# A change to a kernel

A Trainium2 kernel in raw Bass. Each change is traced through the code before it is run; then its result is given, and at the end why.

## The inputs

From the reference program:

~~~python
D_MODEL = 1024
BATCH = 1
SEQ = 256
DEPTH = 4
CHUNK = 64
Q_BLOCK = 128
N_MIXERS = 3
RMS_EPS = 1e-6
NEG_INF = -1e30
SB_HEADS = 16
SB_HEAD_DIM = 64
MLA_HEADS = 16
MLA_NOPE = 64
MLA_ROPE = 32
MLA_V = 64
MLA_Q_RANK = 384
MLA_KV_RANK = 256
ROPE_THETA = 10000.0
SWA_Q_HEADS = 16
SWA_KV_HEADS = 4
SWA_HEAD_DIM = 64
SWA_WINDOW = 128
SWA_WINDOW_CHUNKS = SWA_WINDOW // CHUNK
SWA_KEYS = SWA_WINDOW_CHUNKS * CHUNK
REL_BUCKETS = 32
REL_MAX_DIST = 128
FFN_HIDDEN = -(-8 * D_MODEL // (3 * 256)) * 256
N_SB = (DEPTH + 2) // 3
N_MLA = (DEPTH + 1) // 3
N_SWA = DEPTH // 3
kernel_name = 'interleaved_stickbreak_mla_swa_sink_trunk'
_drawn_inputs = setup_inputs
def setup_inputs(seed: int = 0) -> dict:
    key = jax.random.key(seed)
    ks = iter(jax.random.split(key, 32))
    def w(shape, fan_in):
        return jax.random.normal(next(ks), shape, jnp.float32) * fan_in ** -0.5
    def gain(shape):
        return 1.0 + 0.02 * jax.random.normal(next(ks), shape, jnp.float32)
    def small(shape, s=0.02):
        return s * jax.random.normal(next(ks), shape, jnp.float32)
    D = D_MODEL
    swa_qkv_w = (SWA_Q_HEADS + 2 * SWA_KV_HEADS) * SWA_HEAD_DIM
    return {
        'x': jax.random.normal(next(ks), (BATCH, SEQ, D), jnp.float32),
        'attn_norm': gain((DEPTH, D)),
        'ffn_norm': gain((DEPTH, D)),
        'final_norm': gain((D,)),
        'rel_bias': small((REL_BUCKETS, SWA_Q_HEADS), 0.5),
        'sb_w_qkv': w((N_SB, D, 3 * SB_HEADS * SB_HEAD_DIM), D),
        'sb_w_o': w((N_SB, SB_HEADS * SB_HEAD_DIM, D), SB_HEADS * SB_HEAD_DIM),
        'mla_w_down': w((N_MLA, D, MLA_Q_RANK + MLA_KV_RANK + MLA_ROPE), D),
        'mla_q_norm': gain((N_MLA, MLA_Q_RANK)),
        'mla_kv_norm': gain((N_MLA, MLA_KV_RANK)),
        'mla_w_uq': w((N_MLA, MLA_Q_RANK, MLA_HEADS * (MLA_NOPE + MLA_ROPE)), MLA_Q_RANK),
        'mla_w_ukv': w((N_MLA, MLA_KV_RANK, MLA_HEADS * (MLA_NOPE + MLA_V)), MLA_KV_RANK),
        'mla_w_o': w((N_MLA, MLA_HEADS * MLA_V, D), MLA_HEADS * MLA_V),
        'swa_w_qkv': w((N_SWA, D, swa_qkv_w), D),
        'swa_b_qkv': small((N_SWA, swa_qkv_w)),
        'swa_sinks': small((N_SWA, SWA_Q_HEADS), 0.5),
        'swa_w_o': w((N_SWA, SWA_Q_HEADS * SWA_HEAD_DIM, D), SWA_Q_HEADS * SWA_HEAD_DIM),
        'swa_b_o': small((N_SWA, D)),
        'ffn_w_gate': w((DEPTH, D, FFN_HIDDEN), D),
        'ffn_w_up': w((DEPTH, D, FFN_HIDDEN), D),
        'ffn_w_down': w((DEPTH, FFN_HIDDEN, D), FFN_HIDDEN),
    }
def setup_inputs(seed=0):
    import zlib
    import numpy as np
    out = dict(_drawn_inputs(seed))
    spreads = {}
    factors = {'final_norm': 9.047,
     'mla_q_norm': 8.0,
     'mla_kv_norm': 8.0,
     'swa_b_qkv': 21.956,
     'swa_sinks': 64.0,
     'swa_b_o': 22.312,
     'rel_bias': 6.766}
    for name, (base, spread) in spreads.items():
        noise = np.random.default_rng([zlib.crc32(name.encode()), seed]).standard_normal(out[name].shape)
        drawn = base * np.exp(spread * noise) if base else spread * noise
        out[name] = __import__('jax').numpy.asarray(drawn.astype(out[name].dtype))
    for name, factor in factors.items():
        out[name] = (out[name] * factor).astype(out[name].dtype)
    return out
~~~

## The kernel

This version passes the check below. Parts that the changes do not touch are left out, as marked.

~~~python
import math
from collections import namedtuple
from contextlib import ExitStack
import numpy as np
import concourse.bass as bass
from concourse import mybir
FP32 = mybir.dt.float32
FP32R = mybir.dt.float32r
BF16 = mybir.dt.bfloat16
ALU = mybir.AluOpType
ACT = mybir.ActivationFunctionType
AX_X = mybir.AxisListType.X
P = 128
D = 1024
SEQ = 256
DEPTH = 4
CHUNK = 64
HEADS = 16
HD = 64
KT = D // P
PAIRS = KT // 2
PAIRS_OF_HEADS = HEADS // 2
FFN = -(-8 * D // (3 * 256)) * 256
FFN_CHUNKS = FFN // 256
FFN_T = FFN // P
# ... lines 26 to 29 left out
SB_SCALE = HD ** -0.5
MLA_SCALE = (HD + ROPE) ** -0.5
SWA_SCALE = HD ** -0.5
# ... lines 33 to 41 left out
GATE_BANKS, UP_BANKS, DOWN_BANKS, OUT_LAST_BANK = (0, 2), (4, 6), (2, 3), 3
# ... lines 43 to 54 left out
PIECES = [(u, c * UNIT // n, (c + 1) * UNIT // n) for u, n in enumerate((4, 4, 2)) for c in range(n)]
SHARED = 8 * HEADS * SEQ + 8 * D + 20 * SEQ
# ... lines 57 to 74 left out
def trunk(nc, w, x_in, consts, gains, bv, rel_rows, rel_scratch, out):
    ctx = ExitStack()
    with ctx:
# ... lines 78 to 82 left out
        w_hi = [sb(f"w_hi{i}", [P, UNIT], FP32R) for i in range(SPLIT_SLOTS)]
        w_lo = [sb(f"w_lo{i}", [P, UNIT], FP32R) for i in range(SPLIT_SLOTS)]
        x = sb("x", [P, KT, SEQ])
        x_split = sb("x_split", [P, KT, 2, SEQ], FP32R)
        x_hi, x_lo = x_split[:, :, 0, :], x_split[:, :, 1, :]
        shared = -(-nc.sbuf_base // 32) * 32
        sb("shared", [P, SHARED // 4])
        def placed(name, shape, dt, at):
            return nc.alloc_sbuf_tensor_at(name, shape, dt, offset=shared + at)
# ... lines 92 to 99 stand in the diff
        soft_at = -(-nc.sbuf_base // 32) * 32
        sb("soft", [P, 2, 768])
        soft_split = nc.alloc_sbuf_tensor_at("soft_split", [P, 2, 768], FP32R, offset=soft_at)
        turned = nc.alloc_sbuf_tensor_at("turned", [P, 2, 768], FP32, offset=soft_at)
        neg_sums = sb("neg_sums", [P, 2 * P], FP32R)
        neg_tri, neg_one = neg_sums[:, 0:P], neg_sums[:, P:2 * P]
        scratch = sb("scratch", [P, 6 * 512])
        table = sb("table", [P, C_TABLE])
        vec = sb("vec", [P, G_WIDTH])
# ... lines 109 to 112 left out
        ident_b = sb("ident_b", [P, P], BF16)
# ... lines 114 to 116 left out
        ss = sb("ss", [P, 2, SEQ])
# ... lines 118 to 126 left out
        bank = [two_banks[i // 2][:, 512 * (i % 2):512 * (i % 2) + 512] for i in range(8)]
# ... lines 128 to 132 left out
        lat_hi, lat_lo = o_hi, o_lo
# ... lines 134 to 151 left out
        def both(t):
            return t.unsqueeze(1).to_broadcast([P, 2, SEQ])
        def out_pair(j):
            return x[:, 2 * j:2 * j + 2, :]
        late_squares = (ss[:, 1, :], rope_k[:, :])
        last_squares = scratch[:, 5 * 512:5 * 512 + SEQ]
        def own(h):
            return slice(HD * h, HD * h + HD)
        def others(h):
            return own(1 - h)
        def head_blocks(v):
            return v.rearrange("p (h b q) -> p h b q", h=2, b=2)
        def window_q(r):
            return q_all[:, 2 * r:2 * r + 2, :].rearrange("p a s -> p (a s)").rearrange(
# ... lines 166 to 168 left out
        def window_weights(g):
            return q_all[:, 8 + 2 * (g % 4):10 + 2 * (g % 4), :].rearrange("p a s -> p (a s)")
# ... lines 171 to 191 left out
        cast_done = sem("cast_done")
        lut_summed = sem("lut_summed")
        lut_copied = sem("lut_copied")
        lut_stored = sem("lut_stored")
        rel_loaded = sem("rel_loaded")
        squared = sem("squared")
        two_squared = sem("two_squared")
        scaled = sem("scaled")
        out_ready = sem("out_ready")
        out_stored = sem("out_stored")
        def signals(tag, names):
            return namedtuple(f"Signals_{tag}", names)(*(sem(f"{n}_{tag}") for n in names.split()))
# ... lines 204 to 215 stand in the diff
            return w_hi[slot][:, t * n:(t + 1) * n], w_lo[slot][:, t * n:(t + 1) * n]
        block = ctx.enter_context(nc.Block())
        @block.sync
        def _(sp):
            def piece(i):
                u, first, last = PIECES[i]
                sp.dma_start(raw[u][:, first:last], w[u, :, first:last]).then_inc(piece_loaded[i], 16)
            sp.dma_start(x[:, 0:4, :], x_in[:, 0:4, :]).then_inc(x_loaded[0], 16)
# ... lines 224 to 240 left out
        def _(pool):
# ... lines 242 to 246 left out
            def masks():
                pool.wait_ge(one_loaded, 16)
                pool.tensor_copy(ident_b[:, :], ident).then_inc(cast_done, 1)
                pool.wait_ge(masks_loaded, 16)
                pool.tensor_copy(mask_b[:, :], scratch[:, 0:MASKS]).then_inc(cast_done, 1)
            def model_squares(n):
                tiles = KT if n < NORMS - 1 else KT - 1
                for k in range(tiles):
                    if n % 2 and k >= 6:
                        pool.wait_ge(two_squared, n // 2 * 2 + k - 5)
                        dst = sq_sum if k == 6 else ss[:, 0, :]
# ... lines 258 to 260 left out
                        else:
                            ins.then_inc(norm.ss, 1)
# ... lines 263 to 265 left out
                    elif n < NORMS - 1:
                        pool.wait_ge(norm.lo, 8 * n + (KT if n % 2 and k >= 4 else k + 1))
                    else:
                        pool.wait_ge(norm.x_new, 8 * (n - 1) + k + 1)
                    dst = sq_sum if k == 0 else sq
                    step(pool.tensor_tensor(dst[:, :], x[:, k, :], x[:, k, :], ALU.mult))
                    if k == tiles - 1:
                        pool.tensor_tensor(ss[:, 0, :], sq_sum[:, :], sq[:, :], ALU.add).then_inc(norm.ss, 1)
                    elif k:
                        step(pool.tensor_tensor(sq_sum[:, :], sq_sum[:, :], sq[:, :], ALU.add))
                    if n == NORMS - 1:
                        pool.tensor_scalar(x[:, k, :], x[:, k, :], gain(n, k), 1.0, ALU.mult,
                                           ALU.mult).then_inc(scaled, 1)
            def ffn_products(i):
                f, past = ffn, FFN_CHUNKS * i
                for c in range(FFN_CHUNKS):
                    gate, value = ffn_buf(c, 1), ffn_buf(c, 2)
                    pool.wait_ge(f.silu, past + c + 1)
                    pool.tensor_tensor(gate, gate, both(rstd[:, 0:SEQ]), ALU.mult).then_inc(f.scaled, 1)
                    pool.wait_ge(f.scaled, past + c + 1)
                    pool.wait_ge(f.u_new, past + c + 1)
                    pool.tensor_tensor(value, gate, value, ALU.mult).then_inc(f.hid, 1)
            def latent_squares():
                c = latent
                m = mixer[1]
                pool.wait_ge(norm.rstd, 2 + 1)
                pool.tensor_tensor(rope_k[:, :], rstd[:, 0:SEQ], table[:, C_KROPE:C_KROPE + SEQ],
                                   ALU.mult).then_inc(m.rope_tab, 1)
                for count, (half, tiles) in enumerate(((1, range(KV_TILE, KV_TILE + KVR_T)),
                                                       (0, range(Q_TILE, Q_TILE + QR_T)))):
                    for k in tiles:
                        pool.wait_ge(c.c_new, k // 2 + 1)
                        dst = sq_sum if k == tiles[0] else sq
                        step(pool.tensor_tensor(dst[:, 0:SEQ], lat[:, k, :], lat[:, k, :], ALU.mult))
                        if k == tiles[-1]:
                            pool.tensor_tensor(ss[:, half, :], sq_sum[:, 0:SEQ], sq[:, 0:SEQ],
                                               ALU.add).then_inc(c.ss, 1)
                            pool.wait_ge(c.ss, count + 1)
                        elif k > tiles[0]:
                            step(pool.tensor_tensor(sq_sum[:, 0:SEQ], sq_sum[:, 0:SEQ], sq[:, 0:SEQ], ALU.add))
            def mla_products():
                m = mixer[1]
                for p in range(PAIRS_OF_HEADS):
                    pool.wait_ge(m.inv_new, p + 1)
                    pr, s = mla_weights(p), small[:, p % 4, :]
                    for a in range(2):
# ... lines 312 to 328 stand in the diff
                    pool.wait_ge(m.r_new, g + 1)
                    pr = buf(g % 4, 512).rearrange("p (c s) -> p c s", c=4)
                    r = small[:, g % 4, 12:16].unsqueeze(2).to_broadcast([P, 4, P])
                    pool.tensor_tensor(pr, pr, r, ALU.mult).then_inc(m.p_new, 1)
            def relative_bias():
                pool.wait_ge(lut_copied, 1)
                rows = rel_lut[:, :].unsqueeze(1).to_broadcast([16, CHUNK, 192])
                pool.dma_start(rel_scratch, rows).then_inc(lut_stored, 16)
                pool.wait_ge(lut_stored, 16)
                for a in range(2):
                    src = bass.AP(rel_scratch.tensor, a * CHUNK * 192 + CHUNK - 1,
                                  [[191, CHUNK], [2 * CHUNK * 192, GROUPS], [1, P]])
                    pool.dma_start(rel_bias[HD * a:HD * a + HD, :, :], src).then_inc(rel_loaded, 16)
            for i in range(DEPTH):
# ... lines 343 to 350 stand in the diff
                    latent_squares()
                    mla_products()
                elif i == 2:
                    swa_products()
                model_squares(2 * i + 1)
                ffn_products(i)
            model_squares(NORMS - 1)
        @block.scalar
        def _(act):
# ... lines 360 to 364 left out
            def split(u):
# ... lines 366 to 370 left out
                act.activation(w_hi[slot][:, :], raw[slot][:, :], ACT.Copy).then_inc(hi_done, 1)
            def split_piece(i):
                u, first, last = PIECES[i]
                act.wait_ge(piece_loaded[i], 16)
                act.activation(w_hi[u][:, first:last], raw[u][:, first:last],
                               ACT.Copy).then_inc(hi_done if last == UNIT else piece_hi, 1)
            def norm_hi(n, k):
                if n:
                    act.wait_ge(norm.x_new, 8 * (n - 1) + k + 1)
                act.activation(x_hi[:, k, :], x[:, k, :], ACT.Identity, scale=gain(n, k)).then_inc(norm.hi, 1)
            def first_guess(s, count, first, last):
                act.wait_ge(s.ms, count)
                t = step(act.activation(guess[:, first:last], ms[:, first:last], ACT.Ln))
                act.wait_ge(act_step, t)
                act.activation(guess[:, first:last], guess[:, first:last], ACT.Exp, scale=-0.5).then_inc(s.guess, 1)
# ... lines 386 to 395 left out
            def value_half(m, b_used, n, half):
                act.wait_ge(unit_used, b_used)
                act.wait_ge(norm.rstd, n + 1)
                for t in range(2):
                    act.activation(v_all[:, t, 512 * half:512 * half + 512], bank[SB_V_BANKS[half][t]][:, :],
                                   ACT.Identity, scale=rstd[:, SEQ + t:SEQ + t + 1]).then_inc(m.v_new, 1)
            def stick_breaking(i):
                m, b, n = mixer[i], MIXER_BASE[i], 2 * i
                split(b + 3)
                first_guess(norm, n + 1, 0, SEQ + TOKEN_SUMS[n])
                split(b + 4)
                value_half(m, b + 2, n, 0)
                split(b + 5)
                value_half(m, b + 4, n, 1)
# ... lines 410 to 418 stand in the diff
                    act.wait_ge(one_loaded, 16)
                    act.activation(neg_sums[:, :], table[:, C_NEGTRI:C_NEGTRI + 2 * P], ACT.Copy).then_inc(neg_tri_done, 1)
                def soft(p):
                    e, z = buf(0, 768), two_banks[p % 2][:, 0:768]
                    act.wait_ge(m.z, p + 1)
                    t = step(act.activation(e, z, ACT.Abs))
                    act.wait_ge(act_step, t)
                    t = step(act.activation(e, e, ACT.Exp, scale=-1.0))
                    act.wait_ge(act_step, t)
                    act.activation(e, e, ACT.Ln, bias=1.0).then_inc(m.ln, 1)
                def weights(p):
                    act.wait_ge(m.sums, p + 1)
                    act.activation(buf(2, 768), two_banks[p % 2][:, 0:768], ACT.Exp).then_inc(m.att, 1)
                def out_hi(p):
                    act.wait_ge(m.av, p + 1)
                    act.activation(o_hi[:, p, :], bank[6 + p % 2][:, 0:SEQ], ACT.Copy).then_inc(m.o_hi, 1)
                for p in range(KT):
# ... lines 436 to 438 left out
                    if p < KT - 1:
                        split(b + 8 + p)
                        qk_hi(p + 1)
# ... lines 442 to 444 left out
            def latent_attention(i):
                m, b, n, c = mixer[i], MIXER_BASE[i], 2 * i, latent
# ... lines 447 to 451 left out
                first_guess(norm, n + 1, 0, SEQ + TOKEN_SUMS[n])
# ... lines 453 to 459 left out
                act.activation(k_all[HD:P, 0, :], bank[0][HD:P, 0:SEQ], ACT.Copy).then_inc(m.krope_new, 1)
                act.wait_ge(m.krope_new, 1)
                act.dma_start(k_all[HD:P, 1:HEADS, :],
                              k_all[HD:P, 0:1, :].to_broadcast([HD, HEADS - 1, SEQ])).then_inc(m.kfill, 16)
                split(b + 5)
                def value_part(t, half):
# ... lines 466 to 469 left out
                    act.activation(v_all[:, t, 512 * half:512 * half + 512], bank[MLA_V_BANKS[2 * t + half]][:, :],
                                   ACT.Identity, scale=rstd_c[:, 512 + t:513 + t]).then_inc(m.v_new, 1)
# ... lines 472 to 479 left out
                def exps(p):
# ... lines 481 to 484 left out
                    for late, keys in enumerate((slice(0, P), slice(P, 384))):
                        for a in range(2):
                            act.activation(pr[:, a, keys], lg[:, a, keys], ACT.Exp,
                                           bias=s[:, 4 + 2 * late + a:5 + 2 * late + a],
                                           scale=MLA_SCALE).then_inc(m.exp_new, 1)
                def copy_pt(p):
                    act.wait_ge(m.pt, p + 1)
                    if p >= 2:
                        act.wait_ge(m.av, p - 1)
                    act.activation(mla_turned(p), two_banks[3][:, :].rearrange("p (a s) -> p a s", a=2)[:, :, 0:384],
                                   ACT.Copy).then_inc(m.pt_new, 1)
                def out_hi(p):
                    act.wait_ge(m.av, p + 1)
                    act.activation(o_hi[:, p, :], mla_out(p)[:, 0:SEQ], ACT.Copy).then_inc(m.o_hi, 1)
# ... lines 499 to 512 left out
            def window_attention(i):
                m, b, n = mixer[i], MIXER_BASE[i], 2 * i
                def biased(t):
                    for a in range(2):
                        act.wait_ge(m.q_tmp, t + 1)
                        tile = (8 + a) if t == 0 else 2 * (t - 1) + a
                        dst = k_all[:, a, :].rearrange("p (c s) -> p c s", c=4) if t == 0 else window_q(t - 1)[:, :, a, :]
                        src = buf(4 + t % 2, 512)[:, a * SEQ:(a + 1) * SEQ].rearrange("p (c s) -> p c s", c=4)
                        act.activation(dst, src, ACT.Identity,
# ... lines 522 to 532 left out
                def copy_pt(g):
                    act.wait_ge(m.pt, g + 1)
                    if g >= 4:
                        act.wait_ge(m.av, g - 3)
                    pt, to = bank[6 + g % 2], window_weights(g)
                    act.activation(to[0:HD, 0:P], pt[0:HD, 0:P], ACT.Copy).then_inc(m.pt_new, 1)
                    act.activation(to[:, P:512], pt[:, P:512], ACT.Copy).then_inc(m.pt_new, 1)
                def out_hi(r):
                    act.wait_ge(m.av, 2 * r + 2)
                    act.activation(o_hi[:, 2 * r:2 * r + 2, :], pair(r), ACT.Copy).then_inc(m.o_hi, 1)
                split(b + 3)
                first_guess(norm, n + 1, 0, SEQ + TOKEN_SUMS[n])
# ... lines 545 to 575 left out
            def swiglu(i):
                f, b, n, past = ffn, FFN_BASE[i], 2 * i + 1, FFN_CHUNKS * i
                def gate_half(c):
# ... lines 579 to 581 left out
                    act.activation(ffn_buf(c, 0), halves(GATE_BANKS[c % 2], 1), ACT.Copy).then_inc(f.g_part, 1)
                def up_half(c):
# ... lines 584 to 586 left out
                    act.activation(ffn_buf(c, 2), halves(UP_BANKS[c % 2], 1), ACT.Copy).then_inc(f.u_part, 1)
# ... lines 588 to 592 left out
                def hid_hi_part(c):
                    act.wait_ge(f.hid, past + c + 1)
                    act.activation(hid_split[:, 2 * c:2 * c + 2, 0, :], ffn_buf(c, 2), ACT.Copy).then_inc(f.hi, 1)
                for c in range(FFN_CHUNKS):
                    gate_half(c)
                    if c == 0:
# ... lines 599 to 601 left out
                        first_guess(norm, n + 1, 0, SEQ + TOKEN_SUMS[n])
# ... lines 603 to 614 left out
                for _, is_split, e in DOWN_EVENTS:
                    if is_split:
                        split(b + DOWN_UNIT + e + SPLIT_SLOTS)
                    elif i < DEPTH - 1:
                        norm_hi(n + 1, e)
                    elif e == KT - 1:
                        act.wait_ge(norm.x_new, 8 * n + KT)
# ... lines 622 to 643 left out
            first_guess(norm, NORMS, 0, SEQ)
        @block.vector
        def _(dve):
# ... lines 647 to 651 left out
            def split(u):
# ... lines 653 to 656 left out
                dve.tensor_tensor(w_lo[slot][:, :], raw[slot][:, :], w_hi[slot][:, :].bitcast(FP32),
                                  ALU.subtract).then_inc(lo_done, 1)
            def split_quarter(u, q):
# ... lines 660 to 662 left out
                ins = dve.tensor_tensor(w_lo[slot][:, cols], raw[slot][:, cols], w_hi[slot][:, cols].bitcast(FP32),
                                        ALU.subtract)
                if q == 3:
                    ins.then_inc(lo_done, 1)
            def split_piece(i):
                u, first, last = PIECES[i]
# ... lines 669 to 672 left out
                dve.tensor_tensor(w_lo[u][:, first:last], raw[u][:, first:last],
                                  w_hi[u][:, first:last].bitcast(FP32),
                                  ALU.subtract).then_inc(lo_done if last == UNIT else piece_lo, 1)
            def norm_lo(n, k):
                dve.wait_ge(norm.hi, 8 * n + k + 1)
                dve.scalar_tensor_tensor(x_lo[:, k, :], x[:, k, :], gain(n, k), x_hi[:, k, :].bitcast(FP32),
                                         ALU.mult, ALU.subtract).then_inc(norm.lo, 1)
            def refine(s, count, first, last, dst):
                dve.wait_ge(s.guess, count)
                g, v, r = guess[:, first:last], ms[:, first:last], dst[:, first:last]
                step(dve.tensor_tensor(r, g, g, ALU.mult))
                step(dve.scalar_tensor_tensor(r, r, -0.5, v, ALU.mult, ALU.mult))
                dve.scalar_tensor_tensor(r, r, 1.5, g, ALU.add, ALU.mult).then_inc(s.rstd, 1)
                dve.wait_ge(s.rstd, count)
            def mean_square(n):
                width = SEQ + TOKEN_SUMS[n]
                dve.wait_ge(norm.sums, n + 1)
                dve.tensor_scalar(ms[:, 0:width], bank[6][:, 0:width], 1.0 / D, EPS, ALU.mult,
                                  ALU.add).then_inc(norm.ms, 1)
            def model_rstd(n):
                mean_square(n)
                refine(norm, n + 1, 0, SEQ + TOKEN_SUMS[n], rstd)
            R = rstd[:, 0:SEQ]
            def out_projection(i):
                u, n = FFN_BASE[i] - 4, 2 * i + 1
                def add(t):
                    if t == 6:
                        dve.wait_ge(norm.six, i + 1)
                    else:
                        dve.wait_ge(unit_used, u + t // 2 + 1)
                    src = bank[OUT_LAST_BANK][:, 0:SEQ] if t == 7 else pair(4 + t // 2 % 2)[:, t % 2, :]
                    if i == 2:
                        dve.scalar_tensor_tensor(x[:, t, :], src, vec[:, G_BO + t:G_BO + t + 1], x[:, t, :], ALU.add,
                                                 ALU.add).then_inc(norm.x_new, 1)
                    else:
                        dve.tensor_tensor(x[:, t, :], src, x[:, t, :], ALU.add).then_inc(norm.x_new, 1)
# ... lines 709 to 726 left out
            def out_lo(m, dst, src, hi):
                dve.tensor_tensor(dst, src, hi.bitcast(FP32), ALU.subtract).then_inc(m.o_lo, 1)
            def stick_breaking(i):
                m, b, n = mixer[i], MIXER_BASE[i], 2 * i
                mean_square(n)
                split(b + 3)
                refine(norm, n + 1, 0, SEQ + TOKEN_SUMS[n], rstd)
                for u in range(b + 4, b + 7):
                    split(u)
# ... lines 736 to 753 stand in the diff
                    dve.wait_ge(lut_summed, 1)
                    dve.tensor_copy(rel_lut[:, :], bank[7][0:16, 0:192]).then_inc(lut_copied, 1)
                for p in range(KT):
                    split(b + 7 + p)
                    dve.wait_ge(m.ln, p + 1)
                    for dst in (sp_hi, buf(1, 768)):
                        dve.scalar_tensor_tensor(dst, two_banks[p % 2][:, 0:768], 0.0, buf(0, 768),
                                                 ALU.max, ALU.add).then_inc(m.softplus, 1)
                    if p < KT - 1:
                        qk(p + 1)
                    dve.wait_ge(m.softplus, 2 * p + 2)
                    dve.tensor_tensor(sp_lo, buf(1, 768), sp_hi.bitcast(FP32), ALU.subtract).then_inc(m.sp_lo, 1)
                    if p < KT - 1:
                        qk_low(p + 1)
                    if p > 0:
                        dve.wait_ge(m.o_hi, p)
                        out_lo(m, o_lo[:, p - 1, :], bank[6 + (p - 1) % 2][:, 0:SEQ], o_hi[:, p - 1, :])
                dve.wait_ge(m.o_hi, KT)
                out_lo(m, o_lo[:, KT - 1, :], bank[6 + (KT - 1) % 2][:, 0:SEQ], o_hi[:, KT - 1, :])
                out_projection(i)
            def latent_attention(i):
                m, b, n, c = mixer[i], MIXER_BASE[i], 2 * i, latent
                def latent_lo(k, count):
                    dve.wait_ge(c.hi, count)
                    dve.scalar_tensor_tensor(lat_lo[:, k, :], lat[:, k, :], vec[:, G_CQ + k:G_CQ + k + 1],
                                             lat_hi[:, k, :].bitcast(FP32), ALU.mult, ALU.subtract).then_inc(c.lo, 1)
# ... lines 780 to 782 left out
                dve.tensor_tensor(lat[:, 0:2, :], pair(4), both(R), ALU.mult).then_inc(c.c_new, 1)
                dve.tensor_tensor(lat[:, Q_TILE, :], bank[5][:, SEQ:512], R, ALU.mult).then_inc(c.c_new, 1)
                dve.wait_ge(m.rope_tab, 1)
                dve.tensor_tensor(lat[:, ROT_TILE, :], bank[5][:, 0:SEQ], rope_k[:, :], ALU.mult).then_inc(m.rot_in, 1)
# ... lines 787 to 789 left out
                dve.wait_ge(c.sums, 1)
                dve.tensor_scalar(ms[:, SEQ:514], bank[7][:, 0:258], 1.0 / KV_RANK, EPS, ALU.mult,
                                  ALU.add).then_inc(c.ms, 1)
                dve.wait_ge(unit_used, b + 3)
                dve.tensor_tensor(lat[:, 4:6, :], pair(3), both(R), ALU.mult).then_inc(c.c_new, 1)
# ... lines 795 to 798 left out
                def keys(r):
# ... lines 800 to 803 left out
                    for half in range(2):
                        src = pair(4 + r)[HD * half:HD * half + HD, :, :]
                        f = rstd_c[HD * half:HD * half + HD, SEQ:512].unsqueeze(1).to_broadcast([HD, 2, SEQ])
                        dve.tensor_tensor(k_all[0:HD, 4 * r + half:4 * r + half + 3:2, :], src, f,
                                          ALU.mult).then_inc(m.k_new, 1)
                def queries(r):
# ... lines 810 to 813 left out
                    dve.tensor_tensor(q_all[:, 2 * r:2 * r + 2, :], pair(MLA_Q_BANKS[r]), both(rope_q[:, :]),
                                      ALU.mult).then_inc(m.q_new, 1)
                dve.wait_ge(c.sums, 2)
                dve.tensor_scalar(ms[:, 0:SEQ], bank[1][:, 0:SEQ], 1.0 / Q_RANK, EPS, ALU.mult,
# ... lines 818 to 821 left out
                dve.tensor_tensor(rope_q[:, :], rstd_c[:, 0:SEQ], table[:, C_QROPE:C_QROPE + SEQ],
                                  ALU.mult).then_inc(m.rope_tab, 1)
# ... lines 824 to 829 left out
                def maxima(p):
# ... lines 831 to 839 left out
                    dve.tensor_scalar(s[:, 4:8], s[:, 0:4], -MLA_SCALE, None, ALU.mult).then_inc(m.max_new, 1)
                def sums(p):
# ... lines 842 to 850 left out
                def lo(p):
                    dve.wait_ge(m.o_hi, p + 1)
                    out_lo(m, o_lo[:, p, :], mla_out(p)[:, 0:SEQ], o_hi[:, p, :])
# ... lines 854 to 857 left out
                sums(0)
# ... lines 859 to 861 left out
                sums(1)
                maxima(2)
                for p in range(PAIRS_OF_HEADS):
                    maxima(p + 3)
                    sums(p + 2)
# ... lines 867 to 876 left out
            def window_attention(i):
                m, b, n = mixer[i], MIXER_BASE[i], 2 * i
                def over_rms(t):
# ... lines 880 to 882 left out
                    dve.tensor_tensor(buf(4 + t % 2, 512).rearrange("p (a s) -> p a s", a=2), pair(SWA_BANKS[t]),
                                      both(R), ALU.mult).then_inc(m.q_tmp, 1)
                def windows():
                    dve.wait_ge(bv_loaded, 16)
                    for t in range(3):
# ... lines 888 to 892 left out
                        dve.scalar_tensor_tensor(dst, bank[t][:, 0:256], rstd[:, SEQ + t:SEQ + t + 1], bv_rows[:, :],
                                                 ALU.mult, ALU.add).then_inc(m.v_new, 1)
                def scores(g):
# ... lines 896 to 903 left out
                    bias = rel_bias[:, g, :].unsqueeze(1).to_broadcast([P, 4, P])
                    dve.scalar_tensor_tensor(sc, swa_scores(g)[:, :].rearrange("p (c s) -> p c s", c=4),
                                             SWA_SCALE, bias, ALU.mult, ALU.add).then_inc(m.s_new, 1)
# ... lines 907 to 909 left out
                    dve.tensor_scalar(s[:, 4:8], s[:, 0:4], vec[:, G_SINK + g:G_SINK + g + 1], -1.0, ALU.max,
                                      ALU.mult).then_inc(m.m_new, 1)
# ... lines 912 to 921 left out
                def lo(r):
                    dve.wait_ge(m.o_hi, r + 1)
                    out_lo(m, o_lo[:, 2 * r:2 * r + 2, :], pair(r), o_hi[:, 2 * r:2 * r + 2, :])
# ... lines 925 to 958 left out
            def swiglu(i):
# ... lines 960 to 964 left out
                def gate_scaled(c):
                    dve.wait_ge(f.g_free, past + c + 1)
                    dve.tensor_tensor(ffn_buf(c, 0), ffn_buf(c, 0), both(R), ALU.mult).then_inc(f.g_new, 1)
# ... lines 968 to 971 left out
                def hid_lo_part(c):
                    dve.wait_ge(f.hi, past + c + 1)
                    dve.tensor_tensor(hid_split[:, 2 * c:2 * c + 2, 1, :], ffn_buf(c, 2),
                                      hid_split[:, 2 * c:2 * c + 2, 0, :].bitcast(FP32), ALU.subtract).then_inc(f.lo, 1)
                for c in range(FFN_CHUNKS):
                    gate_sum(c)
                    if c == 0:
# ... lines 979 to 982 left out
                        refine(norm, n + 1, 0, SEQ + TOKEN_SUMS[n], rstd)
# ... lines 984 to 993 left out
                def add(t):
# ... lines 995 to 1000 left out
                    dve.tensor_tensor(x[:, t, :], halves[:, 0, :], x[:, t, :], ALU.add).then_inc(norm.x_new, 1)
# ... lines 1002 to 1008 left out
            dve.memset(k_all[:, 0:2, :], 0.0).then_inc(zeros_set, 1)
# ... lines 1010 to 1025 left out
            for j in range(PAIRS):
                dve.tensor_tensor(out_pair(j), out_pair(j), both(R), ALU.mult).then_inc(out_ready, 1)
        @block.tensor
        def _(pe):
            pe.wait_ge(zeros_set, 1)
            for _ in range(WARM_UP):
                pe.matmul(bank[7][:, 0:SEQ], k_all[:, 0, 0:P], k_all[:, 1, :], start=True, stop=True)
            def moving_weights(dst, wt, xt, first, last):
                (wh, wl), (xh, xl) = wt, xt
                for n, (a, v) in enumerate(((xh, wh), (xl, wh), (xh, wl))):
                    ins = pe.matmul(dst, a, v, start=first and n == 0, stop=last and n == 2, skip_group_check=True)
                return ins
            def product(dst, wt, xs, first, last):
                (wh, wl), xh, xl = wt, xs[:, 0, :], xs[:, 1, :]
                pe.matmul(dst, wh, xh, start=first, stop=False, skip_group_check=True)
                pe.matmul(dst, wh, xl, start=False, stop=False, skip_group_check=True)
                return pe.matmul(dst, wl, xh, start=False, stop=last, skip_group_check=True)
            def high_halves(b, wt, xs, first):
                return pe.matmul(pair(b), wt[0], xs, start=first, stop=False, skip_group_check=True)
            def low_half(b, wt, xs, last):
                return pe.matmul(pair(b)[:, 1, :], wt[1], xs[:, 0, :], start=False, stop=last, skip_group_check=True)
# ... lines 1047 to 1060 left out
            def model_sums(n):
                if n == 0:
                    pe.wait_ge(one_loaded, 16)
                pe.wait_ge(norm.ss, n + 1)
                last = pe.matmul(bank[6][:, 0:SEQ], ones, ss[:, 0, :], start=True, stop=n < NORMS - 1)
# ... lines 1066 to 1068 left out
                for t, first in enumerate((0, P, CHUNK)[:TOKEN_SUMS[n]]):
                    last = pe.matmul(bank[6][:, SEQ + t:SEQ + t + 1], ss[:, 0, first:first + P], ones[:, 0:1],
                                     start=True, stop=True)
                last.then_inc(norm.sums, 1)
            def o_tile(k):
                return o_split[:, k, :, :]
            def out_part(i, j, tiles):
# ... lines 1076 to 1078 left out
                part(u, 4 + j, o_tile, tiles, mixer[i].o_lo, lambda k: k // per_count + 1)
            def out_rest(i):
                done, u = 16 * i, FFN_BASE[i] - 2
                pe.wait_ge(norm.x_new, done + 2)
                two_tiles(u, 4, o_tile)
                pe.wait_ge(lo_done, u + 2)
                pe.wait_ge(norm.x_new, done + 4)
                for k in range(KT):
                    last = product(bank[5][:, 0:SEQ], w_tile((u + 1) % 3, k), o_tile(k), k == 0, k == KT - 1)
                last.then_inc(norm.six, 1)
# ... lines 1089 to 1092 left out
            def head_rows(h):
                return slice(HD * (h % 2), HD * (h % 2) + HD)
            def weighted_values(h, dst, first, second):
                cols = slice(HD * h, HD * h + HD)
                pe.matmul(dst[head_rows(h), 0:SEQ], v_all[:, 0, cols], first, start=True, stop=False,
                          skip_group_check=True)
                return pe.matmul(dst[head_rows(h), P:SEQ], v_all[:, 1, cols], second, start=False, stop=True,
                                 skip_group_check=True)
            def stick_breaking(i):
                m, b, n = mixer[i], MIXER_BASE[i], 2 * i
                for half in range(2):
                    for kq in range(2):
# ... lines 1105 to 1107 left out
                        for k in range(4):
                            kk = 4 * kq + k
# ... lines 1110 to 1114 left out
                            if half == 0:
                                pe.wait_ge(norm.lo, 8 * n + kk + 1)
                            for t in range(2):
                                xt = tuple(v[:, kk, t * P:(t + 1) * P] for v in (x_hi, x_lo))
                                last = moving_weights(bank[SB_V_BANKS[half][t]][:, :], w_tile(u % 3, k, 512), xt, kk == 0,
                                                        kk == KT - 1)
                        last.then_inc(unit_used, 1)
                        if half == 0 and kq == 1:
                            model_sums(n)
                def qk(p, tiles=range(KT)):
                    if tiles[0] == 0:
                        if p >= 2:
                            pe.wait_ge(m.qk_new, 2 * p - 2)
                        pe.wait_ge(lo_done, b + 4 + p + 1)
                    part(b + 4 + p, 4 + p % 2, x_tile, tiles)
# ... lines 1130 to 1155 stand in the diff
                    if i == p == 0:
                        pe.wait_ge(neg_tri_done, 1)
                    for low, done, count in ((0, m.softplus, 2 * p + 2), (1, m.sp_lo, p + 1)):
                        pe.wait_ge(done, count)
                        sp = soft_split[:, low, :]
                        pe.matmul(early, neg_tri, sp[:, 0:512], start=False, stop=False, skip_group_check=True)
                        pe.matmul(late, neg_tri, sp[:, 512:768], start=False, stop=low == 1, skip_group_check=True)
                        last = pe.matmul(head_blocks(early)[:, :, 1, :], neg_one, sp[:, 512:768], start=False,
                                         stop=low == 1, skip_group_check=True)
                    last.then_inc(m.sums, 1)
                def values(p):
                    if p >= 2:
                        pe.wait_ge(m.o_lo, p - 1)
                    pe.wait_ge(m.att, p + 1)
# ... lines 1170 to 1173 left out
                    last.then_inc(m.av, 1)
                pe.wait_ge(m.v_new, 2)
                qk(0)
                if i == 0:
                    pe.wait_ge(rel_in_loaded, 16)
                    pe.wait_ge(table_loaded, 16)
                    pe.wait_ge(cast_done, 2)
# ... lines 1181 to 1183 left out
                for p in range(KT):
                    if p == 1:
                        pe.wait_ge(m.v_new, 4)
# ... lines 1187 to 1193 left out
                    elif p == KT - 2:
# ... lines 1195 to 1205 left out
            def latent_attention(i):
                m, b, n, c = mixer[i], MIXER_BASE[i], 2 * i, latent
                for t in range(3):
                    two_tiles(b + t, MLA_DOWN_BANKS[t], x_tile, norm.lo if t == 0 else None, 8 * n)
# ... lines 1210 to 1213 left out
                def latent_sums(half, b_, tokens):
                    pe.matmul(bank[b_][:, 0:SEQ], ones, ss[:, half, :], start=True, stop=True)
                    return [pe.matmul(bank[b_][:, SEQ + t:SEQ + t + 1], ss[:, half, t * P:(t + 1) * P],
# ... lines 1217 to 1219 left out
                pe.wait_ge(c.ss, 1)
                latent_sums(1, 7, (0, 1)).then_inc(c.sums, 1)
# ... lines 1222 to 1235 left out
                for t in range(2):
                    for half in range(2):
# ... lines 1238 to 1244 left out
                        if t == half == 0:
                            pe.wait_ge(c.ss, 2)
                            pe.matmul(bank[1][:, 0:SEQ], ones, ss[:, 0, :], start=True, stop=True).then_inc(c.sums, 1)
                def queries(r):
                    if r < 4:
                        pe.wait_ge(m.v_new, r + 1)
                    elif r == 6:
# ... lines 1252 to 1254 left out
                    for t in range(2 * r * QR_T, 2 * (r + 1) * QR_T):
# ... lines 1256 to 1264 left out
                        elif a and k == QR_T - 1:
                            last.then_inc(m.q_part, 1)
                def logits(p):
# ... lines 1268 to 1275 left out
                    for a in range(2):
                        h, z = 2 * p + a, mla_scores(p)[:, a, :]
                        for first in (CHUNK, SEQ + CHUNK):
                            pe.matmul(z[:, first:first + CHUNK], ident_b[:, :], mla_mask[:, first:first + CHUNK],
                                      start=first == CHUNK, stop=False, skip_group_check=True)
                        pe.matmul(z[:, 0:P], q_all[:, h, 0:P], k_all[:, h, 0:P], start=False, stop=False,
                                  skip_group_check=True)
                        last = pe.matmul(z[:, P:384], q_all[:, h, P:SEQ], k_all[:, h, :], start=False, stop=True,
                                         skip_group_check=True)
# ... lines 1285 to 1296 left out
                def values(p):
                    if p >= 2:
                        pe.wait_ge(m.o_lo, p - 1)
                    elif p >= 0:
# ... lines 1301 to 1304 left out
                    for first, cols in ((0, slice(0, SEQ)), (P, slice(SEQ, 384))):
                        for a in range(2):
                            h = 2 * p + a
                            last = pe.matmul(mla_out(p)[head_rows(h), first:SEQ],
                                             v_all[:, first // P, HD * h:HD * h + HD], mla_turned(p)[:, a, cols],
                                             start=first == 0, stop=first > 0, skip_group_check=True)
                    last.then_inc(m.av, 1)
# ... lines 1312 to 1319 left out
                for p in range(PAIRS_OF_HEADS):
# ... lines 1321 to 1328 left out
                    elif p == 6:
                        out_part(i, 1, range(0, 4))
                    elif p == 7:
# ... lines 1332 to 1338 left out
            def window_attention(i):
                m, b, n = mixer[i], MIXER_BASE[i], 2 * i
                two_tiles(b, SWA_BANKS[0], x_tile, norm.lo, 8 * n)
# ... lines 1342 to 1369 left out
                def transposes(g):
# ... lines 1371 to 1373 left out
                    elif g == 0:
                        pe.wait_ge(norm.ms, n + 1)
# ... lines 1376 to 1380 left out
                def values(r):
# ... lines 1382 to 1384 left out
                    for c in range(4):
                        for h in range(2):
# ... lines 1387 to 1394 left out
                            if c == 3:
                                last.then_inc(m.av, 1)
# ... lines 1397 to 1408 left out
                pe.wait_ge(m.v_new, 3)
# ... lines 1410 to 1433 left out
            def swiglu(i):
                f, b, n, past = ffn, FFN_BASE[i], 2 * i + 1, FFN_CHUNKS * i
                def two_halves(u, first_bank, runs, new):
                    pe.wait_ge(lo_done, u + 1)
                    for run in runs:
                        for k in run:
                            if new:
                                pe.wait_ge(norm.lo, 8 * n + k + 1)
# ... lines 1442 to 1449 left out
                for c in range(FFN_CHUNKS):
# ... lines 1451 to 1455 left out
                    elif c == 1:
                        pe.wait_ge(norm.ms, n + 1)
                    two_halves(b + 2 * c + 1, UP_BANKS[c % 2], (range(KT),), False)
                pe.wait_ge(f.g_free, past + FFN_CHUNKS - 1)
                for t in range(KT):
                    if t >= 2:
                        pe.wait_ge(norm.x_new, 8 * n + t - 1)
                    first = t * FFN_T
# ... lines 1464 to 1600 left out
~~~

## The check

Each version is built for the chip and then run in the instruction-level simulator with its race detector on. The run must end, and the outputs must be finite and agree with the reference within bounds. A version can fail by a data race, a semaphore race, a deadlock, NaN or inf, wrong values, a read of memory that it has not written, or a refusal by the build. The simulator fills memory that was never written with NaN and refuses most reads of bytes that still belong to an earlier tile. The race detector takes semaphore waits and drains, with what follows from them, as order. Queue order serves between TensorE's matmuls and transposes, except in the row-tile case below; on another engine it does not order a compute instruction's write after an earlier compute instruction's read, whatever the distance. It also counts as data races, when nothing orders them, two engines on one PSUM bank and 32-partition quadrant, reads included; two matmuls from different row tiles of one tiling mode into one bank and quadrant; and two Pool instructions in which different Q7 cores both read or both write the same 16 partitions, the cores being counted from each operand's start partition. A wait on an engine's compute instruction covers its earlier compute instructions. Most reads of SBUF or PSUM bytes last written under another tensor's name are refused, padding included.

## Change 1, to the kernel above

~~~diff
--- before.py
+++ after.py
@@ -92,8 +92,8 @@
         q_all = placed("q_all", [P, HEADS, SEQ], FP32, 0)
         k_all = placed("k_all", [P, HEADS, SEQ], FP32, 4 * HEADS * SEQ)
         v_all = placed("v_all", [P, 2, D], FP32, 8 * HEADS * SEQ)
-        q_split = placed("q_split", [P, 2, 2, SEQ], FP32R, 4 * KT * SEQ)
-        k_split = placed("k_split", [P, 2, SEQ], FP32R, 4 * HEADS * SEQ + 4 * KT * SEQ)
+        qk_both = placed("qk_both", [P, 2, SEQ], FP32, 0)
+        qk_split = placed("qk_split", [P, 2, 2, SEQ], FP32R, 4 * KT * SEQ)
         hid_split = placed("hid_split", [P, FFN_T, 2, SEQ], FP32R, 0)
         o_split = sb("o_split", [P, KT, 2, SEQ], FP32R)
         o_hi, o_lo = o_split[:, :, 0, :], o_split[:, :, 1, :]
@@ -204,12 +204,12 @@
         norm = signals("norm", "six x_new hi lo ss sums ms guess rstd")
         latent = signals("lat", "c_new hi lo ss sums ms guess rstd")
         mixer = [
-            signals("m0", "v_new qk_new q_zero k_hi q_hi k_lo q_lo z ln softplus sp_lo sums att av o_hi o_lo"),
+            signals("m0", "v_new qk_new qk_hi qk_lo z ln softplus sp_lo sums att av o_hi o_lo"),
             signals("m1", "q_part q_new rope_tab rot_in krope_sum krope_new kfill k_part k_new v_part v_new logits max_new "
                           "exp_new sum_new inv_new p_new pt pt_new av o_hi o_lo"),
             signals("m2", "q_tmp q_new v_new v_part logits s_new s_max m_new exp_new sink_new r_new p_new pt pt_new av "
                           "o_hi o_lo"),
-            signals("m3", "v_new qk_new q_zero k_hi q_hi k_lo q_lo z ln softplus sp_lo sums att av o_hi o_lo"),
+            signals("m3", "v_new qk_new qk_hi qk_lo z ln softplus sp_lo sums att av o_hi o_lo"),
         ]
         ffn = signals("ffn", "g_part g_free g_new u_part u_new silu scaled hid hi lo acc")
         def w_tile(slot, t, n=P):
@@ -312,17 +312,6 @@
                         for late, keys in enumerate((slice(0, P), slice(P, 384))):
                             pool.tensor_scalar(pr[:, a, keys], pr[:, a, keys], s[:, 12 + 2 * late + a:13 + 2 * late + a],
                                                1.0, ALU.mult, ALU.mult).then_inc(m.p_new, 1)
-            def query_zeros(i):
-                if i:
-                    pool.wait_ge(norm.x_new, 16 * i)
-                pool.wait_ge(norm.ss, 2 * i + 1)
-                if i == 0:
-                    pool.wait_ge(cast_done, 2)
-                for h in range(2):
-                    if h:
-                        pool.wait_ge(mixer[i].q_zero, 1)
-                    pool.memset(q_split[others(h), :, h, :].bitcast(FP32), 0.0).then_inc(mixer[i].q_zero, 1)
-                pool.wait_ge(mixer[i].q_zero, 2)
             def swa_products():
                 m = mixer[2]
                 for g in range(GROUPS):
@@ -343,8 +332,6 @@
                 model_squares(2 * i)
                 if i == 0:
                     masks()
-                if i % 3 == 0:
-                    query_zeros(i)
                 if i == 0:
                     relative_bias()
                 if i == 1:
@@ -410,9 +397,7 @@
                 split(b + 6)
                 def qk_hi(p):
                     act.wait_ge(m.qk_new, 2 * p + 2)
-                    act.activation(k_split[:, 0, :], k_all[:, p, :], ACT.Copy).then_inc(m.k_hi, 1)
-                    for h in range(2):
-                        act.activation(q_split[own(h), 0, h, :], q_all[own(h), p, :], ACT.Copy).then_inc(m.q_hi, 1)
+                    act.activation(qk_split[:, 0, :, :], qk_both[:, :, :], ACT.Copy).then_inc(m.qk_hi, 1)
                 qk_hi(0)
                 split(b + 7)
                 if i == 0:
@@ -736,18 +721,14 @@
                 def qk(p):
                     dve.wait_ge(unit_used, b + 5 + p)
                     src = bank[4 + p % 2]
-                    dve.scalar_tensor_tensor(q_all[:, p, :], src[:, 0:SEQ], SB_SCALE, R, ALU.mult,
+                    dve.scalar_tensor_tensor(qk_both[:, 0, :], src[:, 0:SEQ], SB_SCALE, R, ALU.mult,
                                              ALU.mult).then_inc(m.qk_new, 1)
-                    dve.tensor_tensor(k_all[:, p, :], src[:, SEQ:512], R, ALU.mult).then_inc(m.qk_new, 1)
+                    dve.tensor_tensor(qk_both[:, 1, :], src[:, SEQ:512], R, ALU.mult).then_inc(m.qk_new, 1)
                 sp_hi, sp_lo = soft_split[:, 0, :], soft_split[:, 1, :]
                 def qk_low(p):
-                    dve.wait_ge(m.k_hi, p + 1)
-                    dve.tensor_tensor(k_split[:, 1, :], k_all[:, p, :], k_split[:, 0, :].bitcast(FP32),
-                                      ALU.subtract).then_inc(m.k_lo, 1)
-                    for h in range(2):
-                        dve.wait_ge(m.q_hi, 2 * p + h + 1)
-                        dve.tensor_tensor(q_split[own(h), 1, h, :], q_all[own(h), p, :],
-                                          q_split[own(h), 0, h, :].bitcast(FP32), ALU.subtract).then_inc(m.q_lo, 1)
+                    dve.wait_ge(m.qk_hi, p + 1)
+                    dve.tensor_tensor(qk_split[:, 1, :, :], qk_both[:, :, :], qk_split[:, 0, :, :].bitcast(FP32),
+                                      ALU.subtract).then_inc(m.qk_lo, 1)
                 qk(0)
                 qk_low(0)
                 if i == 0:
@@ -1130,26 +1111,28 @@
                 def score_banks(p):
                     return bank[2 * (p % 2)], bank[2 * (p % 2) + 1][:, 0:SEQ]
                 def logits(p):
-                    early, late = score_banks(p)
+                    early, late = bank[2 * (p % 2)], bank[2 * (p % 2) + 1]
                     mask = head_blocks(mask_b[:, 0:512])[:, :, 0, :]
                     pe.matmul(head_blocks(early)[:, :, 0, :], ident_b[:, :], mask, start=True, stop=False,
                               skip_group_check=True)
-                    pe.matmul(late, ident_b[:, :], mask, start=True, stop=False, skip_group_check=True)
-                    if p == 0:
-                        pe.wait_ge(m.q_zero, 2)
+                    pe.matmul(late[:, 0:SEQ], ident_b[:, :], mask, start=True, stop=False, skip_group_check=True)
+                    def early_keys(h, key_low, query_low):
+                        return pe.matmul(early[:, SEQ * h:SEQ * h + SEQ], qk_split[own(h), key_low, 1, 0:P],
+                                         qk_split[own(h), query_low, 0, :], start=False, stop=query_low == 1,
+                                         skip_group_check=True)
+                    def late_keys(h, key_low, query_low):
+                        twice = qk_split[own(h), query_low, 0, P:SEQ].unsqueeze(1).to_broadcast([HD, 2, P])
+                        spots = late[:, :].rearrange("p (d h q) -> p d h q", d=2, h=2)[:, :, h, :]
+                        return pe.matmul(spots, qk_split[own(h), key_low, 1, P:SEQ], twice, start=False,
+                                         stop=query_low == 1, skip_group_check=True)
+                    pe.wait_ge(m.qk_hi, p + 1)
                     for key_low, query_low in ((0, 0), (1, 0), (0, 1)):
-                        if query_low:
-                            pe.wait_ge(m.q_lo, 2 * p + 2)
-                        elif key_low:
-                            pe.wait_ge(m.k_lo, p + 1)
-                        else:
-                            pe.wait_ge(m.q_hi, 2 * p + 2)
-                            pe.wait_ge(m.k_hi, p + 1)
-                        kk, qq = k_split[:, key_low, :], q_split[:, query_low, :, :]
-                        pe.matmul(early, kk[:, 0:P], qq.rearrange("p h s -> p (h s)"), start=False, stop=query_low == 1,
-                                  skip_group_check=True)
-                        last = pe.matmul(late, kk[:, P:SEQ], qq[:, :, P:SEQ], start=False, stop=query_low == 1,
-                                         skip_group_check=True)
+                        if key_low:
+                            pe.wait_ge(m.qk_lo, p + 1)
+                        early_keys(0, key_low, query_low)
+                        late_keys(1, key_low, query_low)
+                        early_keys(1, key_low, query_low)
+                        last = late_keys(0, key_low, query_low)
                     last.then_inc(m.z, 1)
                 def keep_sums(p):
                     early, late = score_banks(p)
~~~

### Trace

1. The hunks in order.
- Placement: `q_split` and `k_split` go; `qk_both` [P, 2, SEQ] FP32 comes at offset 0, `qk_split` [P, 2, 2, SEQ] FP32R at `4 * KT * SEQ`.
- Signals of m0 and m3: `q_zero k_hi q_hi k_lo q_lo` become `qk_hi qk_lo`.
- Pool: `query_zeros` and its call are removed.
- ScalarE `qk_hi`: one Copy of `qk_both` into `qk_split[:, 0]`.
- VectorE `qk` writes `qk_both[:, 0]` and `[:, 1]` for every p; `qk_low` is one subtract into `qk_split[:, 1]`.
- TensorE `logits`: `late` is now the whole bank; two K=128 matmuls per term become four K=64 matmuls on `own(h)`, in the order early 0, late 1, early 1, late 0.

2. Placement in bytes. `qk_both` covers 0 to 2·256·4 = 2048, over `q_all[:, 0:2]`. `qk_split` starts at 4·8·256 = 8192 and holds 2·2·256·4 = 4096 bytes, to 12288: the range the old `q_split` had, over `q_all[:, 8:12]`. No growth, and the two do not overlap. Does anything read them under a foreign name? `qk(p)` writes both halves of `qk_both` on 128 partitions, and `qk_hi` reads after `act.wait_ge(m.qk_new, 2 * p + 2)`. `qk_split[:, 0]` and `[:, 1]` are each written whole before the waits on `qk_hi` and `qk_lo`. In layer 2, `window_weights(g)` uses `q_all[:, 8:16]`, and `copy_pt` skips `to[HD:P, 0:P]`; the lines that read it (1387 to 1394) are left out. The last writer before layer 2 is `hid_split` in either version.

3. `qk_both` is one buffer for all p, where `q_all[:, p]` had a slot per p. Does `qk(p + 1)` overwrite it while `qk(p)`'s data is being read?
- ScalarE reader `qk_hi(p)`: VectorE ran `dve.wait_ge(m.qk_hi, p + 1)` in `qk_low(p)` before it reaches `qk(p + 1)`. Closed.
- VectorE reader `qk_low(p)`: same engine, so queue order does not count. The chain is `qk_lo` = p + 1, then `pe.wait_ge(m.qk_lo, p + 1)`, `m.z` = p + 1, `act.wait_ge(m.z, p + 1)` in `soft(p)`, `m.ln` = p + 1, and `dve.wait_ge(m.ln, p + 1)` just above `qk(p + 1)`. For p = 0 the values are 1, 1, 1; for p = 6 they are 7, 7, 7. That chain orders the write.

4. `qk_split` against TensorE's reads. `qk_hi(p + 1)` waits for `qk_new` ≥ 2p + 4, raised by `qk(p + 1)`, which follows `ln` ≥ p + 1 and hence `z` ≥ p + 1, the last matmul of `logits(p)`. A wait on that matmul covers the earlier ones. `qk_low(p + 1)` follows `qk_hi` ≥ p + 2. Both overwrites come after the reads.

5. Semaphore counts. `qk_hi` gets one increment per p, 1 to 8, waited at p + 1 by VectorE and TensorE. `qk_lo` is the same; the wait stands at the term (1, 0) and covers (0, 1) too, since one instruction writes both low halves. `q_zero` has no waiter left. No cycle arises.

6. Waits that left with `query_zeros`: `norm.x_new`, `norm.ss` ≥ 2i + 1, `cast_done` ≥ 2. They guarded the memset, and they also made Pool wait on its own `norm.ss` increment. The next Pool writes in layer 3 are in `model_squares(7)`: `sq_sum` after `pool.wait_ge(norm.lo, ...)`, which lies behind the out projection and so behind `model_sums(6)` with `pe.wait_ge(norm.ss, n + 1)`. The order survives by that route. TensorE keeps its own `pe.wait_ge(cast_done, 2)` for `mask_b`. The first write of `qk_both` in layer 3, over `hid_split`, hits the bytes that `q_all[:, 0]` hit before, behind `dve.wait_ge(unit_used, b + 5 + p)`.

7. Shapes of the new matmuls. `early_keys(h)`: stationary [64, 128] keys 0:128, moving [64, 256] queries, output `early[:, 256h:256h+256]` on 128 partitions. `late_keys(h)`: moving [64, 2, 128] with a zero step, output `spots` at columns 128h and 256 + 128h, 256 columns in all, inside one bank. Both operands start at partition 64h and both are FP32R. The printed lines do not show whether the builder accepts a broadcast moving operand or FP32R at K=64; the Trainium skill does not say.

8. Values and written-bits. The mask matmul into `late[:, 0:SEQ]` has `start=True`; by the Trainium skill, "PSUM — Partial Sum Buffer", that clears the bits of the whole bank on the quadrants written. Columns 0:256 accumulate onto the mask, head h at 128h as before. Columns 256:512 are overwritten first, then summed, and nothing printed reads them, since `soft` takes `[:, 0:768]`. In `early`, head h lands at 256h with the mask on block b = 0. Contraction over the head's own 64 rows equals the old zero-padded sum, so the arithmetic is unchanged.

9. Row tiles. The Trainium skill, "TensorE: Matmul & The Clock Gate", states that the row of the tile position comes from the operands' start partition, and that small-K matmuls in distinct row groups run concurrently. So h = 0 is the tile at row 0 and h = 1 the tile at row 64, both K=64 with M=128, one tiling mode. For p = 0, `early` is bank 0 and `late` is bank 1. The first term (0, 0) issues:
- `early_keys(0)`: row 0, bank 0, columns 0:256, quadrants 0 to 3.
- `late_keys(1)`: row 64, bank 1.
- `early_keys(1)`: row 64, bank 0, columns 256:512, quadrants 0 to 3.
- `late_keys(0)`: row 0, bank 1.

Neighbours in the queue differ in bank or share a row tile. Does anything order the first against the third, or the second against the fourth? No wait, increment or drain stands among the four. `pe.wait_ge(m.qk_hi, p + 1)` precedes all of them. `pe.wait_ge(m.qk_lo, p + 1)` comes later and waits on VectorE, whose `qk_low(0)` does not follow any of these matmuls. The check grants queue order between TensorE instructions except across row tiles of one tiling mode writing one bank and quadrant, and counts two such writes as a race when nothing orders them; disjoint columns are no exemption. One matmul of 256 columns between them is no ordering. `early_keys(0, 0, 0)` and `early_keys(1, 0, 0)` thus write bank 0 unordered, and the two `late_keys` do so in bank 1. In the old code every score matmul had K=128 on one tile.

10. Weighing. Placement, counts, buffer reuse and values close (steps 2 to 6, 8). The row-tile conflict of step 9 is present on every schedule, in `logits(0)` of layer 0, and repeats for every p on banks 0/1 and 2/3. A build refusal of the broadcast or K=64 FP32R operand would come earlier, but no printed line supports it. The run is expected to stop with a data race on bank 0 between the two heads' matmuls.

Verdict before the run: it fails with a data race (chance of passing: 12 in 100).

### Result

The version failed with a data race.

~~~text
PsumBankConflict: PSUM bank conflict (core 0): PE WRITE(banks0) and the earlier PE WRITE(banks0) both use PSUM bank 0, partitions 0-31, and nothing orders them: the earlier instruction is PE instruction #181 and engine PE is only synchronized with PE instructions through #153. PSUM collision: two Tensor Engine matmuls from different row tiles (stationary operands at SBUF partitions 0 and 64, tiling mode 64x128) write the same PSUM bank quadrant (partitions 0-127 and 0-127) without ordering. The PE array runs different row tiles of one tiling mode concurrently; on trn2 this is NRT error 1004 (PSUM_COLLISION) at 4 or more fp32 columns per matmul and silently wrong sums at 1-2 columns.
Prior Instruction I-4260 :  PE Matmult wait:S[qk_hi_m0]>=1 out=[dt.float32@banks0_set:[[1024, 128], [1, 256]]] in=[dt.float32r@qk_split_53_set:[[1024, 64], [1, 256]], dt.float32r@qk_split_53_set+256:[[1024, 64], [1, 128]]] start_tensor_calc=False stop_tensor_calc=False tile_size=(64, 128) tile_position=(0, 0) 
Current Instruction I-4262 :  PE Matmult out=[dt.float32@banks0_set+256:[[1024, 128], [1, 256]]] in=[dt.float32r@qk_split_53_set+65536:[[1024, 64], [1, 256]], dt.float32r@qk_split_53_set+65792:[[1024, 64], [1, 128]]] start_tensor_calc=False stop_tensor_calc=False tile_size=(64, 128) tile_position=(64, 0) 
~~~

## Trying a fix

Step 9 found this fault. I-4260 is `early_keys(0, 0, 0)` at tile_position (0, 0), I-4262 is `early_keys(1, 0, 0)` at (64, 0); both write bank 0, and PE is synchronized only through #153, short of #181. The two `late_keys` repeat the slip in bank 1. In each bank the change between these two K=64 row tiles needs a completion wait or an explicit drain.

~~~diff
--- before.py
+++ after.py
@@ -205,10 +205,10 @@
         latent = signals("lat", "c_new hi lo ss sums ms guess rstd")
         mixer = [
-            signals("m0", "v_new qk_new qk_hi qk_lo z ln softplus sp_lo sums att av o_hi o_lo"),
+            signals("m0", "v_new qk_new qk_hi qk_lo z_half z ln softplus sp_lo sums att av o_hi o_lo"),
             signals("m1", "q_part q_new rope_tab rot_in krope_sum krope_new kfill k_part k_new v_part v_new logits max_new "
                           "exp_new sum_new inv_new p_new pt pt_new av o_hi o_lo"),
             signals("m2", "q_tmp q_new v_new v_part logits s_new s_max m_new exp_new sink_new r_new p_new pt pt_new av "
                           "o_hi o_lo"),
-            signals("m3", "v_new qk_new qk_hi qk_lo z ln softplus sp_lo sums att av o_hi o_lo"),
+            signals("m3", "v_new qk_new qk_hi qk_lo z_half z ln softplus sp_lo sums att av o_hi o_lo"),
         ]
         ffn = signals("ffn", "g_part g_free g_new u_part u_new silu scaled hid hi lo acc")
@@ -1127,12 +1127,13 @@
                                          stop=query_low == 1, skip_group_check=True)
                     pe.wait_ge(m.qk_hi, p + 1)
-                    for key_low, query_low in ((0, 0), (1, 0), (0, 1)):
-                        if key_low:
-                            pe.wait_ge(m.qk_lo, p + 1)
-                        early_keys(0, key_low, query_low)
-                        late_keys(1, key_low, query_low)
-                        early_keys(1, key_low, query_low)
-                        last = late_keys(0, key_low, query_low)
-                    last.then_inc(m.z, 1)
+                    for h in range(2):
+                        if h:
+                            pe.wait_ge(m.z_half, p + 1)
+                        for key_low, query_low in ((0, 0), (1, 0), (0, 1)):
+                            if key_low:
+                                pe.wait_ge(m.qk_lo, p + 1)
+                            early_keys(h, key_low, query_low)
+                            last = late_keys(1 - h, key_low, query_low)
+                        last.then_inc(m.z if h else m.z_half, 1)
                 def keep_sums(p):
                     early, late = score_banks(p)
~~~

Each bank now takes three matmuls from one row tile, then, after `z_half` reaches p + 1, three from the other. That wait covers the first six matmuls, and `z` still marks the last of twelve. Across p, the `softplus` wait in the sums orders bank reuse. `z_half` rises once per p, from an instruction ahead of its wait, so no cycle arises. The main risk is a second fault hidden behind the first, in left-out lines or from the removed Pool waits. Chance of passing: 85 in 100.

The patched version passed the check.

The run confirms that the patch satisfies the check; it was not run on a chip. It cures the fault: `pe.wait_ge(m.z_half, p + 1)` orders the row tiles by completion in both banks. The four-matmul alternation inside a term is given up, while the K=64 matmuls and the single split stay. The forecast's `softplus` route rests on left-out calls, but `pe.wait_ge(m.qk_hi, p + 1)` also orders the score matmuls across p.

## Why change 1 failed

The rule comes from the Trainium skill, "PSUM — Partial Sum Buffer": different row tiles may not write one bank and quadrant at once, and software must order them. The old score matmuls contracted over 128 rows on one tile, with `q_split` zero-padded, so queue order served.

A chip is exposed too: that page reports error 1004 at 4 or more fp32 columns when such writes overlap, and these write 256.

The trace in hindsight. Step 9 decided it, by deriving the two row tiles from `own(h)` before the run. The doubt of step 7 is settled for the build: the message shows float32r operands at tile_size (64, 128), and the patched version keeps the broadcast `twice`. Step 2 left the layer 2 reads open on left-out lines, and step 6's route behind the out projection passes through left-out lines. The patched version keeps the same placement and the removal of `query_zeros`, which settles both in the simulator only. The first run stopped before it could report the bank 1 conflict.

To carry over. When matmuls with K below 128 start their operands at different partitions, as the K=64 halves at partitions 0 and 64 do here, list the bank and quadrants each one writes. Any two from different row tiles of one tiling mode on one bank and quadrant must be ordered by the earlier one's completion, through a semaphore wait or a drain, directly or by a chain; disjoint columns or a matmul in between do not order them.
